# A change to a kernel

A Trainium2 kernel in Tile for eight cores. Each change is traced through the code before it is run; then its result is given, and at the end why.

## The reference

~~~python
import math
import jax, jax.numpy as jnp
from jax import lax
import numpy as np
D_MODEL = 2048
BATCH = 1
SEQ = 256
DEPTH = 1
EPS = 1e-6
CHUNK = 128
A_GROUPS = 8
A_WIDTH = 1024
A_GROUP_DIM = A_WIDTH // A_GROUPS
B_WIDTH = 1024
SHORT_CONV = 3
ATTN_HEADS = 8
ATTN_HEAD_DIM = 128
C_WIDTH = ATTN_HEADS * ATTN_HEAD_DIM
IDX_HEADS = 16
IDX_HEAD_DIM = 64
TOPK_MAX = 256
Q_BLOCK = 128
NUM_BUCKETS = 32
MAX_DISTANCE = 128
NEG_INF = -1e30
SECTION_SIZES = (
    A_WIDTH, A_WIDTH, A_WIDTH,
    B_WIDTH, B_WIDTH, B_WIDTH, B_WIDTH,
    C_WIDTH, C_WIDTH, C_WIDTH, C_WIDTH,
    IDX_HEADS * IDX_HEAD_DIM, IDX_HEAD_DIM, IDX_HEADS,
    D_MODEL, D_MODEL, D_MODEL,
)
IN_COLS = 18512
kernel_name = "hybrid_gated_sgu_shortconv_dsa"
def rmsnorm(x, g):
    xf = x.astype(jnp.float32)
    y = xf * lax.rsqrt(jnp.mean(xf * xf, axis=-1, keepdims=True) + EPS)
    return (y * g.astype(jnp.float32)).astype(x.dtype)
def t5_bucket(dist):
    n = jnp.maximum(dist, 0)
    max_exact = NUM_BUCKETS // 2
    nf = jnp.maximum(n, 1).astype(jnp.float32)
    large = max_exact + (jnp.log(nf / max_exact) / math.log(MAX_DISTANCE / max_exact)
                         * (NUM_BUCKETS - max_exact)).astype(jnp.int32)
    large = jnp.minimum(large, NUM_BUCKETS - 1)
    return jnp.where(n < max_exact, n, large)
def split_columns(p):
    outs = []
    off = 0
    for size in SECTION_SIZES:
        outs.append(p[..., off:off + size])
        off += size
    return outs
def spatial_gating(u, v, ws, bias):
    b_, L, _ = v.shape
    n_chunks = L // CHUNK
    mask = jnp.tril(jnp.ones((CHUNK, CHUNK), dtype=bool))
    ws = jnp.where(mask[None], ws, jnp.zeros_like(ws))
    v5 = v.reshape(b_, n_chunks, CHUNK, A_GROUPS, A_GROUP_DIM)
    mixed = jnp.einsum('gts,bnsgc->bntgc', ws, v5) + bias.T[None, None, :, :, None]
    return u * mixed.reshape(b_, L, A_WIDTH)
def short_gated_conv(gate_b, gate_c, x_in, conv_w):
    cx = gate_c * x_in
    conv = lax.conv_general_dilated(
        cx, conv_w[:, None, :].astype(cx.dtype), window_strides=(1,),
        padding=[(SHORT_CONV - 1, 0)], dimension_numbers=('NWC', 'WIO', 'NWC'),
        feature_group_count=B_WIDTH)
    return gate_b * conv
def dsa_attention(q, k, v, iq, ik, iw, rel_bias, topk):
    b_, L, _ = q.shape
    nb = L // Q_BLOCK
    qb_all = q.reshape(b_, nb, Q_BLOCK, ATTN_HEADS, ATTN_HEAD_DIM).swapaxes(0, 1)
    iq_all = iq.reshape(b_, nb, Q_BLOCK, IDX_HEADS, IDX_HEAD_DIM).swapaxes(0, 1)
    iw_all = (iw * (IDX_HEADS ** -0.5 * IDX_HEAD_DIM ** -0.5)).reshape(
        b_, nb, Q_BLOCK, IDX_HEADS).swapaxes(0, 1)
    k4 = k.reshape(b_, L, ATTN_HEADS, ATTN_HEAD_DIM)
    v4 = v.reshape(b_, L, ATTN_HEADS, ATTN_HEAD_DIM)
    key_pos = jnp.arange(L, dtype=jnp.int32)
    starts = jnp.arange(nb, dtype=jnp.int32) * Q_BLOCK
    scale = ATTN_HEAD_DIM ** -0.5
    gather = jax.vmap(lambda tb, ib: tb[ib])
    def block(args):
        qb, iqb, iwb, start = args
        qpos = start + jnp.arange(Q_BLOCK, dtype=jnp.int32)
        rel = jax.nn.relu(jnp.einsum('bqhd,bsd->bqsh', iqb, ik))
        score = jnp.einsum('bqsh,bqh->bqs', rel, iwb).astype(jnp.float32)
        causal = key_pos[None, None, :] <= qpos[None, :, None]
        score = jnp.where(causal, score, NEG_INF)
        _, idx = lax.top_k(score, topk)
        k_sel = gather(k4, idx)
        v_sel = gather(v4, idx)
        dist = qpos[None, :, None] - idx
        bias = rel_bias[t5_bucket(dist)].astype(jnp.float32)
        logits = jnp.einsum('bqhd,bqkhd->bqhk', qb, k_sel).astype(jnp.float32) * scale
        logits = logits + jnp.transpose(bias, (0, 1, 3, 2))
        logits = jnp.where((dist >= 0)[:, :, None, :], logits, NEG_INF)
        p = jax.nn.softmax(logits, axis=-1)
        return jnp.einsum('bqhk,bqkhd->bqhd', p.astype(v_sel.dtype), v_sel)
    out = lax.map(block, (qb_all, iq_all, iw_all, starts))
    return out.swapaxes(0, 1).reshape(b_, L, C_WIDTH)
def setup_float32(seed: int = 0) -> dict:
    key = jax.random.key(0)
    ks = jax.random.split(key, 14)
    f32 = jnp.float32
    nrm = lambda k, shape, s: jax.random.normal(k, shape, f32) * s
    return {
        "x": nrm(ks[0], (BATCH, SEQ, D_MODEL), 1.0),
        "norm_g": 1.0 + nrm(ks[1], (DEPTH, D_MODEL), 0.02),
        "w_in": nrm(ks[2], (DEPTH, D_MODEL, IN_COLS), D_MODEL ** -0.5),
        "a_ws": nrm(ks[3], (DEPTH, A_GROUPS, CHUNK, CHUNK), CHUNK ** -0.5),
        "a_b": 1.0 + nrm(ks[4], (DEPTH, A_GROUPS, CHUNK), 0.1),
        "b_conv": nrm(ks[5], (DEPTH, SHORT_CONV, B_WIDTH), SHORT_CONV ** -0.5),
        "p_a": nrm(ks[6], (DEPTH, A_WIDTH, D_MODEL), A_WIDTH ** -0.5),
        "p_b": nrm(ks[7], (DEPTH, B_WIDTH, D_MODEL), B_WIDTH ** -0.5),
        "p_c": nrm(ks[8], (DEPTH, C_WIDTH, D_MODEL), C_WIDTH ** -0.5),
        "w_o": nrm(ks[9], (DEPTH, D_MODEL, D_MODEL), D_MODEL ** -0.5),
        "rel_bias": nrm(ks[10], (NUM_BUCKETS, ATTN_HEADS), 0.5),
        "final_g": 1.0 + nrm(ks[11], (D_MODEL,), 0.02),
    }
def reference_float32(x, norm_g, w_in, a_ws, a_b, b_conv, p_a, p_b, p_c, w_o, rel_bias, final_g):
    L = x.shape[1]
    topk = min(TOPK_MAX, L // 4)
    for l in range(DEPTH):
        h = rmsnorm(x, norm_g[l])
        proj = jnp.einsum('bsd,de->bse', h, w_in[l])
        (a_u, a_v, a_z, b_bg, b_cg, b_x, b_z, c_q, c_k, c_v, c_z,
         i_q, i_k, i_w, g_a, g_b, g_c) = split_columns(proj)
        y_a = spatial_gating(a_u, a_v, a_ws[l], a_b[l]) * jax.nn.silu(a_z)
        y_b = short_gated_conv(b_bg, b_cg, b_x, b_conv[l]) * jax.nn.silu(b_z)
        y_c = dsa_attention(c_q, c_k, c_v, i_q, i_k, i_w, rel_bias, topk) * jax.nn.silu(c_z)
        m = (jax.nn.sigmoid(g_a) * (y_a @ p_a[l])
             + jax.nn.sigmoid(g_b) * (y_b @ p_b[l])
             + jax.nn.sigmoid(g_c) * (y_c @ p_c[l]))
        x = x + m @ w_o[l]
    return rmsnorm(x, final_g)
_drawn_inputs = setup_float32
def setup_float32(seed=0):
    import zlib
    import numpy as np
    out = dict(_drawn_inputs(seed))
    spreads = {}
    factors = {'norm_g': 3.01, 'final_g': 8.444, 'a_b': 5.079, 'rel_bias': 4.338}
    for name, (base, spread) in spreads.items():
        noise = np.random.default_rng([zlib.crc32(name.encode()), seed]).standard_normal(out[name].shape)
        drawn = base * np.exp(spread * noise) if base else spread * noise
        out[name] = __import__('jax').numpy.asarray(drawn.astype(out[name].dtype))
    for name, factor in factors.items():
        out[name] = (out[name] * factor).astype(out[name].dtype)
    return out
def setup_inputs():
    return {k: jnp.asarray(v).astype(jnp.bfloat16) for k, v in setup_float32(0).items()}
def reference(**inputs):
    out = reference_float32(**{k: v.astype(jnp.float32) for k, v in inputs.items()})
    return jax.tree.map(lambda v: v.astype(jnp.bfloat16), out)
~~~

## The kernel

This version passes the check below.

~~~python
import math
import ml_dtypes
import numpy as np
from concourse import bass, mybir
from concourse.libnrt import PhysicalAddress, get_dma_mask_from_physical, logical_to_physical_core_id
ALL = ("core_a", "core_b", "hbm")
BF = mybir.dt.bfloat16
F32 = mybir.dt.float32
ACT = mybir.ActivationFunctionType
ALU = mybir.AluOpType
AX = mybir.AxisListType
NEG = -1e30
GONE = -3e38
EVEN = (11264, 8192, 1024, 0, 2048, 6144)
ODD = (7168, 10240, 9216, 5120, 4096, 3072)
AHEAD = 10
EARLY = 20
LATE = 42
GATES = (12368, 14416, 16464)
def input_shard_spec():
    return {
        "a_ws": (None, ALL, None, None),
        "a_b": (None, ALL, None),
        "b_conv": (None, None, ALL),
        "p_a": (None, None, ALL),
        "p_b": (None, None, ALL),
        "p_c": (None, None, ALL),
        "w_o": (None, None, ALL),
        "rel_bias": (None, ALL),
        "final_g": (ALL,),
    }
def bf(a):
    return np.ascontiguousarray(np.asarray(a, dtype=np.float32).astype(ml_dtypes.bfloat16))
def bias_runs():
    n = 255 - np.arange(256)
    nf = np.maximum(n, 1).astype(np.float32)
    large = 16 + (np.log(nf / np.float32(16)) / np.float32(math.log(8.0)) * np.float32(16)).astype(np.int32)
    bucket = np.where(n < 16, n, np.minimum(large, 31))
    edges = [0] + [i for i in range(1, 256) if bucket[i] != bucket[i - 1]] + [256]
    return [(lo, hi, int(bucket[lo])) for lo, hi in zip(edges, edges[1:]) if bucket[lo] >= 16]
def consts():
    causal = np.where(np.arange(256)[None, :] <= np.arange(256)[:, None], 0.0, NEG)
    return bf(causal)
def send_pair(tc, cc, recv, src, dst):
    for arm in tc.SwitchCoreId([mybir.EngineType.Pool], n=128):
        base = arm.logical - arm.logical % 8
        me = arm.logical % 8
        phys = tuple(logical_to_physical_core_id(base + r, arm.node_id_4, trn_type="TRN2") for r in range(8))
        par = me & 1
        pa = PhysicalAddress.from_phys(phys[me ^ 1])
        m = get_dma_mask_from_physical(arm.pa.phys, phys[me ^ 1])
        cc.remote_dma_fused([bass.RemoteDMATransfer(dma_engine_mask=m, srcs=[src[:, 1 - par]], dsts=[bass.Dst(dst[:, par], rid=pa.rid, pnc=pa.pnc, write_sem=recv.sem)])])
    cc.wait_inc(recv, 16, acquire=[dst[:]])
class Stream:
    def __init__(self, nc, early, pool, sources, late):
        self.late = late
        self.early = early
        self.nc, self.pool, self.sources, self.tiles = nc, pool, sources, []
    def load(self, last):
        while len(self.tiles) <= min(last, len(self.sources) - 1):
            if len(self.tiles) < LATE:
                pool, name = (self.early, "e") if len(self.tiles) < EARLY else (self.pool, "w")
                t = pool.tile([128, 4, 256], BF, name=name)
            else:
                t = self.late.tile([128, 8, 256], BF, name=f"late{len(self.tiles) - LATE}")
            self.nc.sync.dma_start(out=t[:], in_=self.sources[len(self.tiles)])
            self.tiles.append(t)
    def get(self, i):
        self.load(i + (AHEAD if i >= EARLY else AHEAD - 4))
        return self.tiles[i]
def send_first(tc, cc, messages):
    for arm in tc.SwitchCoreId([mybir.EngineType.Pool], n=128):
        base = arm.logical - arm.logical % 8
        me = arm.logical % 8
        first = logical_to_physical_core_id(base, arm.node_id_4, trn_type="TRN2")
        pa = PhysicalAddress.from_phys(first)
        m = get_dma_mask_from_physical(arm.pa.phys, first)
        for recv, src, dst in messages:
            cc.remote_dma_fused([bass.RemoteDMATransfer(dma_engine_mask=m, srcs=[src], dsts=[bass.Dst(dst[:, me, 0:src.shape[1]], rid=pa.rid, pnc=pa.pnc, write_sem=recv.sem)])])
        if me == 0:
            for recv, src, dst in messages:
                cc.wait_inc(recv, 96, acquire=[dst[:]])
def kernel(tc, ins, outs):
    nc = tc.nc
    x, out = ins["x"][0], outs[0][0]
    w_in = ins["w_in"][0].rearrange("(k p) c -> p k c", p=128)
    causal_np = consts()
    causal_d = nc.inline_tensor(causal_np, name="causal_d")
    scratch = nc.dram_tensor("bias_rows", [23, 512], BF)
    with tc.sbuf_pool(name="sb", bufs=1) as sb, tc.sbuf_pool(name="we", bufs=7) as we, tc.sbuf_pool(name="wp", bufs=11) as wp, tc.sbuf_pool(name="lp", bufs=1) as lp, \
            tc.psum_pool(name="acc", bufs=3) as acc, tc.psum_pool(name="trp", bufs=2) as trp, tc.psum_pool(name="att", bufs=3) as att:
        def T(shape, dt, name):
            return sb.tile(shape, dt, name=name)
        rik = T([64, 8, 32], BF, "rik")
        rq = T([128, 8, 2, 32], BF, "rq")
        r1 = T([128, 2, 3, 256], BF, "r1")
        r2 = T([128, 2, 2, 256], BF, "r2")
        r3 = T([128, 2, 1, 256], BF, "r3")
        rk = T([80, 8, 32], F32, "rk")
        rmask = T([32, 8, 256], BF, "rmask")
        yall = [T([128, 8, 256], BF, f"yall{i}") for i in range(3)]
        mall = [T([128, 8, 128], BF, f"mall{i}") for i in range(4)]
        fin = [T([128, 8, 132], F32, f"fin{i}") for i in range(2)]
        fsq = T([128, 8, 3], F32, "fsq")
        g1 = T([128, 2, 3, 256], BF, "g1")
        g2 = T([128, 2, 2, 256], BF, "g2")
        g3 = T([128, 2, 1, 256], BF, "g3")
        wi_own = T([128, 2, 80], BF, "wi_own")
        xn = T([128, 4, 2, 512], BF, "xn")
        def load_x(eng, b):
            eng.dma_start(out=xn[:, b], in_=x[:, 512 * b:512 * b + 512].rearrange("(h p) c -> p h c", p=128))
        ident_t = T([128, 128], BF, "ident")
        ident = ident_t[:]
        rows = T([16, 128], BF, "rows")
        tapb = T([128, 3], BF, "tapb")
        load_x(nc.sync, 0)
        load_x(nc.scalar, 1)
        nc.scalar.dma_start(out=rows[:], in_=ins["norm_g"][0].rearrange("(k p) -> k p", p=128))
        nc.gpsimd.memset(ident, 0.0)
        nc.gpsimd.affine_select(out=ident, in_=ident, pattern=[[-1, 128]], compare_op=ALU.not_equal, fill=1.0, base=0, channel_multiplier=1)
        sel = T([128, 4, 128], BF, "sel")
        nc.gpsimd.memset(sel[:], 0.0)
        nc.gpsimd.affine_select(out=sel[:].rearrange("p g (a j) -> p g a j", a=4), in_=sel[:].rearrange("p g (a j) -> p g a j", a=4), pattern=[[-1, 4], [-4, 4], [0, 32]], compare_op=ALU.not_equal, fill=1.0, base=-64, channel_multiplier=1)
        zeros = T([128, 512], BF, "zeros")
        nc.vector.memset(zeros[:], 0.0)
        frow = T([23, 512], BF, "frow")
        nc.vector.memset(frow[:, 256:512], NEG)
        warm = T([128, 8], F32, "warm")
        nc.vector.memset(warm[:], 0.0)
        nc.scalar.activation(out=warm[:, 0:1], in_=warm[:, 1:2], func=ACT.Tanh)
        pid = nc.sync.partition_id()
        par = pid % 2
        def pair_cols(j):
            return EVEN[j] + 128 * pid + par * (ODD[j] - EVEN[j] - 128)
        pieces = []
        for col in [pair_cols(j) for j in range(6)] + [g + 256 * pid for g in GATES]:
            pieces += [w_in[:, 4 * b:4 * b + 4, bass.ds(col, 256)] for b in range(4)]
        pieces[0:8] = [pieces[4 * n + b] for b in range(4) for n in range(2)]
        for name in ("p_a", "p_c", "p_b"):
            v = ins[name][0].rearrange("(r p) c -> p r c", p=128)
            pieces += [v[:, 4 * b:4 * b + 4, :] for b in range(2)]
        v = ins["w_o"][0].rearrange("(r p) c -> p r c", p=128)
        pieces += [v[:, 8 * b:8 * b + 8, :] for b in range(2)]
        st_ = Stream(nc, we, wp, pieces, lp)
        st_.load(1)
        load_x(nc.sync, 2)
        st_.load(3)
        load_x(nc.sync, 3)
        st_.load(4)
        rb = T([23, 32], BF, "rb")
        nc.sync.dma_start(out=rb[:], in_=ins["rel_bias"].rearrange("b o -> o b").to_broadcast([23, 32]))
        st_.load(5)
        nc.sync.dma_start(out=wi_own[:], in_=w_in[:, bass.ds(2 * pid, 2), 12288:12368])
        st_.load(6)
        fold = T([128, 128], BF, "fold")
        nc.vector.memset(fold[:], 0.0)
        eye32 = fold[:, 0:32]
        with nc.allow_low_precision(reason="each sum has one term that is not zero"):
            nc.vector.tensor_reduce(out=eye32, in_=ident.rearrange("p (g j) -> p j g", g=4), axis=AX.X, op=ALU.add)
        for i in range(2):
            nc.vector.memset(fin[i][:], 0.0)
        nc.vector.memset(fin[0][:, 0, 130:131], 1e-6)
        nc.vector.memset(fsq[:], 0.0)
        nc.vector.memset(fsq[:, 0, 2:3], 1e-6)
        causal = T([32, 256], BF, "causal")
        ws = T([128, 128], BF, "ws")
        ab = T([128, 128], BF, "ab")
        with tc.manual_schedule(), tc.collective(replica_groups=[list(range(8))], shared_outs=[t[:] for t in (rik, rq, r1, r2, r3, rk, rmask, *yall, *mall, *fin, fsq)], sems=15) as cc:
            s = cc.sems
            def gather(dst, src, sem):
                cc.remote_dma_broadcast_einops(dst, src, remote_sem=sem, repeat="R p f -> S p R f")
                cc.wait_inc(sem, 16, acquire=[dst])
            ppid = nc.gpsimd.partition_id()
            idle = att.tile([128, 512], F32, name="at")
            for i in range(5):
                nc.tensor.matmul(idle[:], lhsT=zeros[:, 0:128], rhs=zeros[:], start=True, stop=True)
            ones = T([128, 128], mybir.dt.float32r, "ones")
            nc.gpsimd.memset(ones[:].bitcast(F32), 1.0)
            mhalf = T([128, 2], F32, "mhalf")
            nc.gpsimd.memset(mhalf[:], -0.5)
            iwT = T([128, 32], BF, "iwT")
            dg = T([128, 4, 32], F32, "dg")
            iq = T([128, 2, 2, 4, 32], BF, "iq")
            for t in (iwT, iq):
                nc.gpsimd.memset(t[:], 0.0)
            xT = T([128, 16, 256], BF, "xT")
            ss = T([128, 2, 4], F32, "ss")
            junk = T([128, 512], BF, "junk")
            junk2 = T([128, 512], BF, "junk2")
            ps0, ps1 = [acc.tile([128, 2, 256], F32, name="ps") for _ in range(2)]
            def transposes(b):
                pool, name = ((trp, "tp"), (att, "at"))[b % 2]
                tiles = [pool.tile([128, 4, 256], BF, name=name) for _ in range(2)]
                for kk in range(4):
                    for h in range(2):
                        nc.tensor.transpose(tiles[kk % 2][:, kk // 2, 128 * h:128 * h + 128], xn[:, b, h, 128 * kk:128 * kk + 128], ident)
                return tiles
            def scaled(b, tiles):
                for kk in range(4):
                    k = 4 * b + kk
                    if kk % 2:
                        nc.scalar.activation(out=xT[:, k, :], in_=tiles[1][:, kk // 2, :], func=ACT.Copy, scale=gcol[:, k:k + 1])
                    else:
                        nc.vector.tensor_scalar(out=xT[:, k, :], in0=tiles[0][:, kk // 2, :], scalar1=gcol[:, k:k + 1], scalar2=None, op0=ALU.mult)
            def squares(b):
                nc.scalar.activation(out=junk[:], in_=xn[:, b, 0, :], func=ACT.Square, accum_out=ss[:, 0, b:b + 1])
                nc.vector.scalar_tensor_tensor(out=junk2[:], in0=xn[:, b, 1, :], scalar=1.0, in1=xn[:, b, 1, :], op0=ALU.mult, op1=ALU.mult, accum_out=ss[:, 1, b:b + 1])
            def part(ps, base, b, lo=0, hi=4):
                w = st_.get(base + b)
                for kk in range(lo, hi):
                    k = 4 * b + kk
                    for h in range(2):
                        nc.tensor.matmul(ps[:, h, :], lhsT=w[:, kk, 128 * h:128 * h + 128], rhs=xT[:, k, :], start=k == 0 and h == 0, stop=k == 15 and h == 1)
            t0 = transposes(0)
            gp = att.tile([128, 4, 256], BF, name="at")
            nc.tensor.transpose(gp[:, 0, 0:16], rows[0:16, :], ident[0:16, 0:16])
            gcol = T([128, 16], F32, "gcol")
            nc.vector.tensor_copy(out=gcol[:], in_=gp[:, 0, 0:16])
            scaled(0, t0)
            scaled(1, transposes(1))
            squares(0)
            squares(1)
            def both(b):
                part(ps0, b, b)
                part(ps1, b + 1, b)
            both(0)
            scaled(2, transposes(2))
            squares(2)
            both(1)
            squares(3)
            scaled(3, transposes(3))
            both(2)
            part(ps0, 3, 3, 0, 2)
            s2 = T([128, 2], F32, "s2")
            nc.vector.tensor_reduce(out=s2[:], in_=ss[:], axis=AX.X, op=ALU.add)
            nc.vector.tensor_scalar(out=s2[:], in0=s2[:], scalar1=1.0 / 2048, scalar2=1e-6, op0=ALU.mult, op1=ALU.add)
            rstd = T([128, 2], F32, "rstd")
            nc.gpsimd.tensor_tensor(out=rstd[:], in0=s2[:], in1=mhalf[:], op=ALU.pow)
            xk = T([128, 2, 256], BF, "xk")
            nc.gpsimd.tensor_copy(out=xk[:], in_=xT[:, bass.ds(ppid * 2, 2), :])
            xown = T([128, 2, 256], BF, "xown")
            nc.gpsimd.tensor_copy(out=xown[:], in_=xn[:, bass.ds(ppid // 2, 1), :, bass.ds((ppid % 2) * 256, 256)].rearrange("p o h c -> p (o h) c"))
            nc.sync.dma_start(out=causal[:], in_=causal_d[bass.ds(pid * 32, 32), :])
            nc.sync.dma_start(out=ws[:], in_=ins["a_ws"][0, 0])
            diag = T([128, 2, 128], mybir.dt.float32r, "diag")
            rp = att.tile([128, 512], F32, name="at")
            for h in range(2):
                nc.vector.tensor_scalar(out=diag[:, h, :], in0=ident, scalar1=rstd[:, h:h + 1], scalar2=None, op0=ALU.mult)
            nc.tensor.matmul(rp[:, 0:256], lhsT=ones[:], rhs=diag[:].rearrange("p h q -> p (h q)"), start=True, stop=True)
            rbc = T([128, 256], F32, "rbc")
            nc.scalar.activation(out=rbc[:], in_=rp[:, 0:256], func=ACT.Copy)
            rbc2 = rbc[:].unsqueeze(1).to_broadcast([128, 2, 256])
            def evac(dst, ps):
                nc.vector.tensor_tensor(out=dst, in0=ps, in1=rbc2, op=ALU.mult)
            nc.sync.dma_start(out=tapb[:], in_=ins["b_conv"][0].rearrange("t c -> c t"))
            kp = att.tile([128, 512], F32, name="at")
            for k in range(2):
                nc.tensor.matmul(kp[0:80, 0:256], lhsT=wi_own[:, k, :], rhs=xk[:, k, :], start=k == 0, stop=k == 1)
            kpart = T([80, 256], F32, "kpart")
            nc.scalar.activation(out=kpart[:], in_=kp[0:80, 0:256], func=ACT.Copy)
            cc.remote_dma_broadcast_einops(rk[:], kpart[:], remote_sem=s[13], rearrange="R p (S q) -> S p R q")
            cc.wait_inc(s[13], 16, acquire=[rk[:]])
            part(ps0, 3, 3, 2, 4)
            evac(g1[:, :, 0, :], ps0[:])
            cc.remote_dma_broadcast_einops(rq[:], g1[:, :, 0, :], remote_sem=s[1], rearrange="R p h (S q) -> S p R h q")
            cc.wait_inc(s[1], 16, acquire=[rq[:]])
            for lo, hi, bucket in bias_runs():
                nc.gpsimd.tensor_copy(out=frow[:, lo:hi], in_=rb[:, bucket:bucket + 1].to_broadcast([23, hi - lo]))
            nc.gpsimd.tensor_copy(out=frow[:, 240:256], in_=rb[:, 15::-1])
            part(ps1, 4, 3)
            evac(g1[:, :, 1, :], ps1[:])
            def section(base):
                ps = acc.tile([128, 2, 256], F32, name="ps")
                for b in range(4):
                    part(ps, base, b)
                return ps
            ps2 = acc.tile([128, 2, 256], F32, name="ps")
            def part2(b):
                w = st_.get(8 + b)
                for kk in range(4):
                    k = 4 * b + kk
                    for t in range(2):
                        nc.tensor.matmul(ps2[:, t, :], lhsT=xT[:, k, 128 * t:128 * t + 128], rhs=w[:, kk, :], start=k == 0 and t == 0, stop=k == 15 and t == 1)
            part2(0)
            part2(1)
            iko = T([64, 32], BF, "iko")
            with nc.allow_low_precision(reason="the sums of eight float32 terms are rounded once"):
                nc.vector.tensor_reduce(out=iko[:], in_=rk[0:64].rearrange("p r q -> p q r"), axis=AX.X, op=ALU.add)
                nc.vector.tensor_reduce(out=iwT[64:80, :], in_=rk[64:80].rearrange("p r q -> p q r"), axis=AX.X, op=ALU.add)
            gather(rik[:], iko[:], s[0])
            wsm = T([128, 128], BF, "wsm")
            nc.gpsimd.affine_select(out=wsm[:], in_=ws[:], pattern=[[-1, 128]], compare_op=ALU.is_ge, fill=0.0, base=0, channel_multiplier=1)
            part2(2)
            nc.sync.dma_start(out=scratch[:, :], in_=frow[:])
            wps = att.tile([128, 4, 128], F32, name="at")
            for g in range(4):
                nc.tensor.matmul(wps[:, 0, 32 * g:32 * g + 32], lhsT=sel[:, g, :], rhs=iwT[:], start=g == 0, stop=g == 3)
            nc.vector.tensor_tensor(out=dg[:], in0=wps[:, 0, :].rearrange("p (g q) -> p g q", g=4), in1=eye32.unsqueeze(1).to_broadcast([128, 4, 32]), op=ALU.mult)
            hw = T([128, 4], F32, "hw")
            nc.vector.tensor_reduce(out=hw[:], in_=dg[:], axis=AX.X, op=ALU.add)
            part2(3)
            for t in range(2):
                nc.scalar.activation(out=g1[:, :, 2, 128 * t:128 * t + 128], in_=ps2[:, t, :].rearrange("p (h c) -> p h c", h=2), func=ACT.Copy, scale=rstd[:, t:t + 1])
            send_pair(tc, cc, s[2], g1, r1)
            nc.gpsimd.tensor_copy(out=r1[:, bass.ds(ppid % 2, 1)], in_=g1[:, bass.ds(ppid % 2, 1)])
            bias = T([128, 256], BF, "bias")
            masked = T([128, 384], BF, "masked")
            ikT = T([128, 256], BF, "ikT")
            for t in range(2):
                nc.vector.tensor_tensor(out=ikT[64 * t:64 * t + 64, :], in0=rik[:].rearrange("p r f -> p (r f)"), in1=rbc[0:64, :], op=ALU.mult)
            for t in range(2):
                half = slice(64 * t, 64 * t + 64)
                nc.vector.tensor_copy(out=iq[half, t], in_=rq[half, 0:8:2].rearrange("p r h q -> p h r q"))
            relu = T([128, 4, 256], BF, "relu")
            ps3 = acc.tile([128, 2, 256], F32, name="ps")
            part(ps3, 12, 0)
            for t in range(2):
                rs = att.tile([128, 512], F32, name="at")
                for h in range(2):
                    nc.tensor.matmul(rs[:, 256 * h:256 * h + 256], lhsT=iq[:, t, h].rearrange("p r q -> p (r q)"), rhs=ikT[:], start=True, stop=True)
                nc.scalar.activation(out=relu[:, t::2, :], in_=rs[:].rearrange("p (a b) -> p a b", a=2), func=ACT.Relu)
            heads = [T([128, 256], F32, f"heads{g}") for g in range(3)] + [T([128, 256], BF, "heads3")]
            for n, g in enumerate((0, 2, 1, 3)):
                if n == 0:
                    nc.vector.tensor_scalar(out=heads[0][:], in0=relu[:, g, :], scalar1=hw[:, g:g + 1], scalar2=None, op0=ALU.mult)
                else:
                    nc.vector.scalar_tensor_tensor(out=heads[n][:], in0=relu[:, g, :], scalar=hw[:, g:g + 1], in1=heads[n - 1][:], op0=ALU.mult, op1=ALU.add)
            part(ps3, 12, 1)
            tp = trp.tile([128, 4, 256], BF, name="tp")
            nc.tensor.transpose(tp[:, 0, 0:128], wsm[:], ident)
            taps = T([128, 3], F32, "taps")
            nc.gpsimd.tensor_copy(out=taps[:], in_=tapb[:])
            wsT = T([128, 128], BF, "wsT")
            nc.scalar.activation(out=wsT[:], in_=tp[:, 0, 0:128], func=ACT.Copy)
            nc.scalar.dma_start(out=ab[:], in_=ins["a_b"][0].to_broadcast([128, 128]))
            part(ps3, 12, 2)
            part(ps3, 12, 3, 0, 1)
            qT, kT, cz, cv, av = r1[:, 1, 0, :], r1[:, 0, 1, :], r1[:, 1, 1, :], r1[:, 1, 2, :], r1[:, 0, 2, :]
            sps = att.tile([128, 512], F32, name="at")
            nc.tensor.matmul(sps[:, 0:128], lhsT=qT[:, 0:128], rhs=kT[:, 0:128], start=True, stop=True)
            nc.tensor.matmul(sps[:, 128:384], lhsT=qT[:, 128:256], rhs=kT, start=True, stop=True)
            mp = att.tile([128, 512], F32, name="at")
            for n in range(2):
                nc.tensor.matmul(mp[:, 128 * n:128 * n + 128], lhsT=av[:, 128 * n:128 * n + 128], rhs=wsT[:], start=True, stop=True)
            sp = att.tile([128, 512], F32, name="at")
            nc.tensor.matmul(sp[:, 0:256], lhsT=fold[:], rhs=heads[3][:], start=True, stop=True)
            score = T([32, 256], F32, "score")
            nc.vector.tensor_tensor(out=score[:], in0=sp[0:32, 0:256], in1=causal[:], op=ALU.add)
            part(ps3, 12, 3, 1, 4)
            nc.sync.dma_start(out=bias[:], in_=bass.AP(scratch, 127, [[504, 16], [511, 8], [1, 256]]))
            top = T([32, 8], F32, "top")
            for i in range(8):
                nc.vector.max(out=top[:], in_=score[:])
                nc.vector.match_replace(out=score[:], in_to_replace=top[:], in_values=score[:], imm_value=GONE)
                if i == 4:
                    evac(g2[:, :, 0, :], ps3[:])
            mask = T([32, 256], BF, "mask")
            nc.vector.tensor_scalar(out=mask[:], in0=score[:], scalar1=-2e38, scalar2=NEG, op0=ALU.is_gt, op1=ALU.mult)
            gather(rmask[:], mask[:], s[4])
            def silu2(z, name):
                t = T([128, 256], BF, "t" + name)
                nc.scalar.activation(out=t[:], in_=z, func=ACT.Tanh, scale=0.5)
                o = T([128, 256], BF, "s" + name)
                nc.vector.scalar_tensor_tensor(out=o[:], in0=t[:], scalar=1.0, in1=z, op0=ALU.add, op1=ALU.mult)
                return o
            sz = silu2(cz, "c")
            mix = T([128, 2, 128], F32, "mix")
            nc.vector.tensor_tensor(out=mix[:], in0=mp[:, 0:256].rearrange("p (n t) -> p n t", n=2), in1=ab[:].unsqueeze(1).to_broadcast([128, 2, 128]), op=ALU.add)
            ps4 = section(16)
            evac(g2[:, :, 1, :], ps4[:])
            send_pair(tc, cc, s[3], g2, r2)
            nc.gpsimd.tensor_copy(out=r2[:, bass.ds(ppid % 2, 1)], in_=g2[:, bass.ds(ppid % 2, 1)])
            au, az, bx, bcg = r2[:, 0, 0, :], r2[:, 0, 1, :], r2[:, 1, 0, :], r2[:, 1, 1, :]
            bz, bbg = r3[:, 0, 0, :], r3[:, 1, 0, :]
            cx = T([128, 258], F32, "cx")
            nc.gpsimd.memset(cx[:, 0:2], 0.0)
            nc.gpsimd.tensor_tensor(out=cx[:, 2:258], in0=bcg, in1=bx, op=ALU.mult)
            ps5 = section(20)
            for a in range(4):
                own = slice(32 * a, 32 * a + 32)
                nc.vector.tensor_tensor(out=masked[own, 0:128], in0=bias[own, 128:256], in1=rmask[:, a, 0:128], op=ALU.add)
                nc.vector.tensor_tensor(out=masked[own, 128:384], in0=bias[own, :], in1=rmask[:, a + 4, :], op=ALU.add)
            lg = T([128, 384], F32, "lg")
            nmx = T([128, 2], F32, "nmx")
            sm = T([128, 2], F32, "sm")
            pr = T([128, 384], BF, "pr")
            pn = T([128, 384], BF, "pn")
            HALVES = ((0, 128), (128, 256))
            for h, (lo, n) in enumerate(HALVES):
                nc.vector.scalar_tensor_tensor(out=lg[:, lo:lo + n], in0=sps[:, lo:lo + n], scalar=128 ** -0.5, in1=masked[:, lo:lo + n], op0=ALU.mult, op1=ALU.add)
                nc.vector.tensor_reduce(out=nmx[:, h:h + 1], in_=lg[:, lo:lo + n], axis=AX.X, op=ALU.max, negate=True)
                nc.scalar.activation(out=pr[:, lo:lo + n], in_=lg[:, lo:lo + n], func=ACT.Exp, bias=nmx[:, h:h + 1], accum_out=sm[:, h:h + 1])
            evac(g3[:, :, 0, :], ps5[:])
            send_pair(tc, cc, s[6], g3, r3)
            nc.gpsimd.tensor_copy(out=r3[:, bass.ds(ppid % 2, 1)], in_=g3[:, bass.ds(ppid % 2, 1)])
            nc.vector.reciprocal(out=sm[:], in_=sm[:])
            sa = silu2(az, "a")
            for h, (lo, n) in enumerate(HALVES):
                nc.scalar.activation(out=pn[:, lo:lo + n], in_=pr[:, lo:lo + n], func=ACT.Copy, scale=sm[:, h:h + 1])
            nc.vector.tensor_tensor(out=sa[:], in0=sa[:], in1=au, op=ALU.mult)
            ya = T([128, 256], BF, "ya")
            nc.vector.tensor_tensor(out=ya[:], in0=mix[:].rearrange("p n t -> p (n t)"), in1=sa[:], op=ALU.mult)
            cc.remote_dma_broadcast_einops(yall[0][:], ya[:], remote_sem=s[5], repeat="R p f -> S p R f")
            cv1 = T([128, 256], F32, "cv1")
            nc.scalar.activation(out=cv1[:], in_=cx[:, 0:256], func=ACT.Copy, scale=taps[:, 0:1])
            tg = [None] * 3
            def gate(i, ps):
                if i < 2:
                    gf = lp.tile([128, 8, 256], BF, name=f"late{i}")[:, 0:4].bitcast(F32).rearrange("p (a b) c -> p a (b c)", a=2)
                else:
                    gf = T([128, 2, 256], F32, f"gf{i}")[:]
                evac(gf, ps[:])
                tg[i] = T([128, 2, 256], BF, f"tg{i}")
                nc.scalar.activation(out=tg[i][:], in_=gf, func=ACT.Tanh, scale=0.5)
            psg = section(24)
            psh = acc.tile([128, 2, 256], F32, name="ps")
            part(psh, 28, 0)
            part(psh, 28, 1)
            part(psh, 28, 2, 0, 2)
            tp = trp.tile([128, 4, 256], BF, name="tp")
            tpf = tp[:].rearrange("p a b -> p (a b)")
            for i in range(3):
                nc.tensor.transpose(tpf[:, 128 * i:128 * i + 128], pn[:, 128 * i:128 * i + 128], ident)
            part(psh, 28, 2, 2, 4)
            part(psh, 28, 3, 0, 1)
            pT = T([128, 384], BF, "pT")
            nc.vector.tensor_copy(out=pT[:], in_=tpf[:, 0:384])
            op = att.tile([128, 512], F32, name="at")
            nc.tensor.matmul(op[:, 0:128], lhsT=cv[:, 0:128], rhs=pT[:, 0:128], start=True, stop=True)
            nc.tensor.matmul(op[:, 128:256], lhsT=cv[:, 0:128], rhs=pT[:, 128:256], start=True, stop=False)
            nc.tensor.matmul(op[:, 128:256], lhsT=cv[:, 128:256], rhs=pT[:, 256:384], start=False, stop=True)
            def tap(i):
                nc.vector.scalar_tensor_tensor(out=cv1[:], in0=cx[:, i:i + 256], scalar=taps[:, i:i + 1], in1=cv1[:], op0=ALU.mult, op1=ALU.add)
            tap(1)
            tap(2)
            yc = T([128, 256], BF, "yc")
            nc.vector.tensor_tensor(out=yc[:], in0=op[:, 0:256], in1=sz[:], op=ALU.mult)
            cc.remote_dma_broadcast_einops(yall[2][:], yc[:], remote_sem=s[5], repeat="R p f -> S p R f")
            cc.wait_inc(s[5], 32, acquire=[yall[0][:], yall[2][:]])
            sb_ = silu2(bz, "b")
            nc.vector.tensor_tensor(out=sb_[:], in0=sb_[:], in1=bbg, op=ALU.mult)
            yb = T([128, 256], BF, "yb")
            nc.vector.tensor_tensor(out=yb[:], in0=cv1[:], in1=sb_[:], op=ALU.mult)
            gather(yall[1][:], yb[:], s[12])
            gate(0, psg)
            part(psh, 28, 3, 1, 4)
            gate(1, psh)
            gate(2, section(32))
            nc.scalar.activation(out=warm[:, 2:3], in_=tg[2][:, 0, 0:1], func=ACT.Sqrt, scale=0.0)
            x4 = T([128, 256], BF, "x4")
            nc.gpsimd.tensor_scalar(out=x4[:], in0=xown[:, 1, :], scalar1=4.0, scalar2=None, op0=ALU.mult)
            fg = T([128, 256], BF, "fg")
            nc.scalar.dma_start(out=fg[:], in_=ins["final_g"][:].unsqueeze(0).to_broadcast([128, 256]))
            for h in range(2):
                tok = slice(128 * h, 128 * h + 128)
                for t in range(2):
                    terms = []
                    for n, i in enumerate((0, 2, 1)):
                        ps = acc.tile([128, 2, 256], F32, name="ps") if n == 0 else att.tile([128, 2, 256], F32, name="at")
                        for r in range(8):
                            w = st_.get(36 + 2 * n + r // 4)
                            nc.tensor.matmul(ps[:, 0, 0:128], lhsT=w[:, r % 4, 128 * t:128 * t + 128], rhs=yall[i][:, r, tok], start=r == 0, stop=r == 7)
                        term = T([128, 128], F32, f"term{h}{t}{i}")
                        nc.vector.scalar_tensor_tensor(out=term[:], in0=tg[i][:, t, tok], scalar=1.0, in1=ps[:, 0, 0:128], op0=ALU.add, op1=ALU.mult)
                        terms.append(term)
                        if n == 1:
                            nc.vector.tensor_tensor(out=terms[0][:], in0=terms[0][:], in1=terms[1][:], op=ALU.add)
                    mT = T([128, 128], BF, f"mT{h}{t}")
                    nc.vector.tensor_tensor(out=mT[:], in0=terms[0][:], in1=terms[2][:], op=ALU.add)
                    recv = s[8 + t] if h else s[7]
                    cc.remote_dma_broadcast_einops(mall[2 * h + t][:], mT[:], remote_sem=recv, repeat="R p f -> S p R f")
                    if h:
                        cc.wait_inc(recv, 16, acquire=[mall[2 + t][:]])
                    elif t:
                        cc.wait_inc(recv, 32, acquire=[mall[0][:], mall[1][:]])
            for h in range(2):
                msg = T([128, 132], F32, f"msg{h}")
                body = msg[:, 0:128].bitcast(BF)
                sums = T([128, 2], F32, "sums") if h else msg[:, 128:130]
                edge = 160
                for i, c in enumerate((slice(0, edge), slice(edge, 256))):
                    po = acc.tile([128, 2, 256], F32, name="ps")
                    pc = po[:, 0, c]
                    last = h == 1 and i == 1
                    if last:
                        nc.tensor.matmul(pc, lhsT=ident, rhs=x4[:, c], start=True, stop=False)
                    for t in range(2):
                        for r in range(8):
                            w = st_.get(LATE + r // 4).rearrange("p (r t) c -> p r t c", t=2)
                            nc.tensor.matmul(pc, lhsT=mall[2 * h + t][:, r, :], rhs=w[:, r % 4, t, c], start=not last and t == 0 and r == 0, stop=t == 1 and r == 7)
                    squared = T([128, c.stop - c.start], BF, f"squared{h}{i}")
                    if last:
                        nc.scalar.activation(out=squared[:], in_=pc, func=ACT.Square, scale=0.25 * 2048 ** -0.5, accum_out=sums[:, i:i + 1])
                        nc.vector.scalar_tensor_tensor(out=body[:, c], in0=pc, scalar=0.25, in1=fg[:, c], op0=ALU.mult, op1=ALU.mult)
                    else:
                        res = T([128, c.stop - c.start], F32, f"res{h}{i}")
                        nc.vector.scalar_tensor_tensor(out=res[:], in0=pc, scalar=0.25, in1=xown[:, h, c], op0=ALU.mult, op1=ALU.add)
                        nc.scalar.activation(out=squared[:], in_=res[:], func=ACT.Square, scale=2048 ** -0.5, accum_out=sums[:, i:i + 1])
                        nc.vector.tensor_tensor(out=body[:, c], in0=res[:], in1=fg[:, c], op=ALU.mult)
                send_first(tc, cc, [(s[10], msg[:, 0:130], fin[0])] if h == 0 else [(s[11], sums[:], fsq), (s[14], msg[:, 0:128], fin[1])])
            for h in range(2):
                st = T([128, 1], F32, f"st{h}")
                nc.vector.tensor_reduce(out=st[:], in_=fsq[:] if h else fin[0][:, :, 128:131], axis=AX.XY, op=ALU.add)
                nc.vector.reciprocal(out=st[:], in_=st[:])
                nc.scalar.activation(out=st[:], in_=st[:], func=ACT.Sqrt)
                o = T([128, 8, 256], BF, f"o{h}")
                for lo, hi in ((0, 2), (2, 4), (4, 8)):
                    nc.vector.tensor_scalar(out=o[:, lo:hi], in0=fin[h][:, lo:hi, 0:128].bitcast(BF), scalar1=st[:], scalar2=None, op0=ALU.mult)
                    nc.sync.dma_start(out=out[128 * h:128 * h + 128, 256 * lo:256 * hi], in_=o[:, lo:hi, :].rearrange("p r f -> p (r f)"))
~~~

## The check

Each version is built for the chip and then run in the instruction-level simulator with its race detector on. The run must end, and the outputs must be finite and agree with the reference within bounds. A version can fail by a data race, a semaphore race, a deadlock, NaN or inf, wrong values, a read of memory that it has not written, or a refusal by the build. The simulator fills memory that was never written with NaN and refuses most reads of bytes that still belong to an earlier tile. Tile gives a tile its slot at its first write; tiles of one tag take their slots in the order in which the code first writes them, while other ready work may be reordered; a deadlock over slots is found when the kernel is built. The race detector takes semaphore waits and drains, with what follows from them, as order. Queue order serves between TensorE's matmuls and transposes, except in the row-tile case below; on another engine it does not order a compute instruction's write after an earlier compute instruction's read, whatever the distance. It also counts as data races, when nothing orders them, two engines on one PSUM bank and 32-partition quadrant, reads included; two matmuls from different row tiles of one tiling mode into one bank and quadrant; and two Pool instructions in which different Q7 cores both read or both write the same 16 partitions, the cores being counted from each operand's start partition. A wait on an engine's compute instruction covers its earlier compute instructions. Most reads of SBUF or PSUM bytes last written under another tensor's name are refused, padding included.

## Change 1, to the kernel above

~~~diff
--- before.py
+++ after.py
@@ -118,9 +118,6 @@
         nc.scalar.dma_start(out=rows[:], in_=ins["norm_g"][0].rearrange("(k p) -> k p", p=128))
         nc.gpsimd.memset(ident, 0.0)
         nc.gpsimd.affine_select(out=ident, in_=ident, pattern=[[-1, 128]], compare_op=ALU.not_equal, fill=1.0, base=0, channel_multiplier=1)
-        sel = T([128, 4, 128], BF, "sel")
-        nc.gpsimd.memset(sel[:], 0.0)
-        nc.gpsimd.affine_select(out=sel[:].rearrange("p g (a j) -> p g a j", a=4), in_=sel[:].rearrange("p g (a j) -> p g a j", a=4), pattern=[[-1, 4], [-4, 4], [0, 32]], compare_op=ALU.not_equal, fill=1.0, base=-64, channel_multiplier=1)
         zeros = T([128, 512], BF, "zeros")
         nc.vector.memset(zeros[:], 0.0)
         frow = T([23, 512], BF, "frow")
@@ -154,9 +151,8 @@
         st_.load(6)
         fold = T([128, 128], BF, "fold")
         nc.vector.memset(fold[:], 0.0)
-        eye32 = fold[:, 0:32]
         with nc.allow_low_precision(reason="each sum has one term that is not zero"):
-            nc.vector.tensor_reduce(out=eye32, in_=ident.rearrange("p (g j) -> p j g", g=4), axis=AX.X, op=ALU.add)
+            nc.vector.tensor_reduce(out=fold[:, 0:32], in_=ident.rearrange("p (g j) -> p j g", g=4), axis=AX.X, op=ALU.add)
         for i in range(2):
             nc.vector.memset(fin[i][:], 0.0)
         nc.vector.memset(fin[0][:, 0, 130:131], 1e-6)
@@ -178,8 +174,7 @@
             nc.gpsimd.memset(ones[:].bitcast(F32), 1.0)
             mhalf = T([128, 2], F32, "mhalf")
             nc.gpsimd.memset(mhalf[:], -0.5)
-            iwT = T([128, 32], BF, "iwT")
-            dg = T([128, 4, 32], F32, "dg")
+            iwT = T([96, 32], F32, "iwT")
             iq = T([128, 2, 2, 4, 32], BF, "iq")
             for t in (iwT, iq):
                 nc.gpsimd.memset(t[:], 0.0)
@@ -292,12 +287,11 @@
             nc.gpsimd.affine_select(out=wsm[:], in_=ws[:], pattern=[[-1, 128]], compare_op=ALU.is_ge, fill=0.0, base=0, channel_multiplier=1)
             part2(2)
             nc.sync.dma_start(out=scratch[:, :], in_=frow[:])
-            wps = att.tile([128, 4, 128], F32, name="at")
-            for g in range(4):
-                nc.tensor.matmul(wps[:, 0, 32 * g:32 * g + 32], lhsT=sel[:, g, :], rhs=iwT[:], start=g == 0, stop=g == 3)
-            nc.vector.tensor_tensor(out=dg[:], in0=wps[:, 0, :].rearrange("p (g q) -> p g q", g=4), in1=eye32.unsqueeze(1).to_broadcast([128, 4, 32]), op=ALU.mult)
+            iwt = T([32, 32], F32, "iwt")
+            nc.vector.transpose(out=iwt[:], in_=iwT[64:96, :])
             hw = T([128, 4], F32, "hw")
-            nc.vector.tensor_reduce(out=hw[:], in_=dg[:], axis=AX.X, op=ALU.add)
+            for a in range(4):
+                nc.vector.tensor_copy(out=hw[32 * a:32 * a + 32, :], in_=iwt[:, 4 * a:4 * a + 4])
             part2(3)
             for t in range(2):
                 nc.scalar.activation(out=g1[:, :, 2, 128 * t:128 * t + 128], in_=ps2[:, t, :].rearrange("p (h c) -> p h c", h=2), func=ACT.Copy, scale=rstd[:, t:t + 1])
~~~

### Trace

1. Hunks in order.
- Setup: `sel` with its Pool memset and `affine_select` goes.
- Fold: the alias `eye32` goes; the reduce writes `fold[:, 0:32]` directly.
- Collective head: `iwT` turns from [128,32] BF into [96,32] F32; `dg` goes.
- Score weights: one `att` tile of tag "at" (`wps`), its four matmuls, the DVE multiply and the reduce go. New are `iwt` [32,32] F32, one DVE transpose from `iwT[64:96, :]`, and four DVE copies into `hw`.
- No semaphore of `cc` is touched.

2. Are the removed names read elsewhere? `sel` was read only by the `wps` matmuls, `eye32` only by the `dg` multiply, and `dg` only by the reduce into `hw`. No printed line still names them. `fold` is still memset whole, then columns 0..31 get the same sum, and `lhsT=fold[:]` for `sp` reads all 128 columns, all written. Nothing dangles.

3. Index meaning, before. The `affine_select` puts 1 where p - 4a - g - 64 = 0, so `sel[64+4a+g, g, 32a+j]` = 1 for every j. Hence `wps[32a+j, 32g+q]` = `iwT[64+4a+g, q]`. The multiply keeps q = j, so `hw[32a+j, g]` = `iwT[64+4a+g, j]`.

4. Index meaning, after. The transpose gives `iwt[q, c]` = `iwT[64+c, q]`. Copy a takes `iwt[:, 4a:4a+4]` to partitions 32a..32a+31:
- a=0: `hw[q, g]` = `iwT[64+g, q]`.
- a=1: `hw[32+q, g]` = `iwT[68+g, q]`.
- a=3: `hw[96+q, g]` = `iwT[76+g, q]`; the highest row is 79.

This equals step 3 for all 16 heads. Columns 16..31 of `iwt` are never used. All 128 partitions of `hw` are written, four values each.

5. Are all bytes of the transpose's input written? `iwT[64:80]` comes from the DVE reduce of `rk[64:80]`. Rows 80..95 come from `nc.gpsimd.memset(t[:], 0.0)` in `for t in (iwT, iq)`, which now covers 96 rows. The slice 64:96 ends exactly at the tile's end. No unwritten row is read, and the padding rows are zero rather than NaN.

6. Dtypes. The reduce now goes from F32 `rk` to F32 `iwT`, inside the `allow_low_precision` block, so that check has less to object to than before. The transpose is F32 to F32, the copies F32 to F32, and `hw` stays F32 as a pointer scalar. The index weights lose one bf16 rounding, which brings the scores nearer to a float32 reference; heads[3] is still rounded to bf16 afterwards. Any changed top-k choice should move toward the reference.

7. Is the DVE transpose legal? The Trainium skill says that VectorE transposes in 32x32 blocks, SBUF to SBUF, with both dims multiples of 32. Here the operand is exactly one block, [32,32], starting on quadrant boundaries (64 in, 0 out). Changing quadrant between input and output of a DVE op already occurs in `ikT[64 * t:...]` from `rik[:]`. Whether 4-byte elements are allowed, the Trainium skill does not say; no printed line forbids it. This remains a residual risk under the build.

8. Are the copies legal? Each has one SBUF input starting at partition 0 and an output at 0, 32, 64 or 96, 32 partitions by 4 elements. With one tensor input none of them is the two-quadrant instruction that can hang VectorE. The removed multiply had both inputs at partition 0 (one in PSUM), so its absence takes away no protection that the printed lines lean on.

9. Order. Do queue neighbours leave a race? Pool memset of `iwT` → DVE reduce → DVE transpose → four copies → the `scalar1=hw[:, g:g + 1]` reads. A DVE read after a DVE write is not safe by queue order, but these are ordinary Tile tiles with access history, so Tile emits the waits. The transpose overlaps both the reduce and the memset, and each copy overlaps the transpose. `hw`, `iwt` and `iwT` are single-use names, with no slot reuse to wait for. `manual_schedule` fixes the order of issue; the rest of the kernel, such as `s2` to `rstd`, rests on the same generated waits.

10. Pool cores: the memset of `iwT` starts at partition 0, like its neighbours `mhalf` and `iq`, so each 16-partition group belongs to the same core in each. Removing the `sel` pair leaves ident's `affine_select` before later memsets, all from partition 0. Clean.

11. Rotation of tag "at", three slots. First writes: idle 0, gp 1 and the block-1 transposes 2, 0 (whichever of those comes first merely permutes the slots), the block-3 transposes 1, 2, rp 0, kp 1. Formerly wps 2, rs 0, rs 1, sps 2, mp 0, sp 1. Now rs 2, rs 0, sps 1, mp 2, sp 0. `sps` waits for the `kpart` copy, which is long past; `mp` waits for the first Relu and `sp` for the second, both issued earlier. `sp` is read by the score add, `mp` by `mix`, and `sps` until `lg`. `op` comes next and takes a slot whose reader precedes it. No wait points forward, so no cycle arises.

12. Removed waits. The PE no longer waits for `iwT` nor for Pool's `sel`; its later operands `iq`, `ikT`, `wsm` and `heads[3]` carry their own dependencies. DVE no longer waits for PE at `wps`; the `evac` of ps3 and the `ikT` multiply have their own. The gather of `iko` does not involve these tiles. PSUM: one bank user fewer, and `wps` was nobody's seed, as `rs` starts with `start=True` over all the columns it reads.

13. Space: `sel` (1024 bytes per partition) and `dg` (512) go; `iwT` grows by 64 and `iwt` adds 128. The sum falls. The names "iwT" and "iwt" differ by case and are separate tiles.

14. Weighing. The values, coverage and slots all close. The riskiest access is the F32 transpose reading `iwT[64:96, :]`, whose upper 16 rows are closed by the memset over all of `iwT`; its dtype legality is the one thing not shown. The forecast is a pass, with a refusal by the build as the next most likely result.

Verdict before the run: it passes the check (chance of passing: 84 in 100).

### Result

The version passed the check.

## Why change 1 passed

A near version gave wrong values:

~~~text
AssertionError: relative error 7.816570e-02 > 2e-2
assert 0.07816570178146975 < 0.02
~~~

From that version to this one:

~~~diff
--- before.py
+++ after.py
@@ -292,5 +292,5 @@
             hw = T([128, 4], F32, "hw")
             for a in range(4):
-                nc.vector.tensor_copy(out=hw[32 * a:32 * a + 32, :], in_=iwt[:, a:16:4])
+                nc.vector.tensor_copy(out=hw[32 * a:32 * a + 32, :], in_=iwt[:, 4 * a:4 * a + 4])
             part2(3)
             for t in range(2):
~~~

The easiest place to break is the column choice in the copies. Each score partition block a (32 partitions) and relu column g stands for head 4a+g. `rq[half, 0:8:2]` takes sender 2a, which holds heads 4a to 4a+3, and `relu[:, t::2, :]` puts head 4a+2h+t in column g = 2h+t. So `hw[32a+j, g]` must be the weight of head 4a+g for query j. After the transpose, column c of `iwt` is head c, so `in_=iwt[:, 4 * a:4 * a + 4]` delivers exactly that.

The near version's `iwt[:, a:16:4]` delivers head a+4g. For a=1 that is 1, 5, 9, 13 instead of 4, 5, 6, 7. The two agree only where a = g, 4 of 16 pairs. Every element is written and finite, so no NaN shows, and with either slice Tile's generated waits leave no race. The scores are wrong, the eight rounds of `nc.vector.max` likely choose other keys, and the message is `relative error 7.816570e-02 > 2e-2`. Only that one slice differs between the versions.

The rule comes from the code: the weight's layout must match the head layout of `relu`. The transpose's unused input rows 80 to 95 hold zeros from `nc.gpsimd.memset(t[:], 0.0)`.

The trace in hindsight. The forecast was right. Step 4 decided it, with step 3: head 4a+g in both versions, recounted and correct. One detail is false: step 2's "`sel` was read only by the `wps` matmuls"; its own `affine_select` read it too (`in_=sel[:]...`), and went with it, so nothing changes. The slot rotation of step 11 and the bytes of step 13 recount correctly. The result settles step 7's doubt for the build and the simulator: the F32 transpose of one [32,32] block is accepted. A chip run is not run. Step 9's "`manual_schedule` fixes the order of issue" rested on a meaning that is not printed; its generated waits carry the argument.

To carry over. When a selection matmul is replaced by a transpose and block copies, write out the source index for each block and column (here 4a+g against a+4g) and compare it with the layout of the tensor it multiplies.
